# A change to a kernel

A Trainium2 kernel in raw Bass. Each change is traced through the code before it is run; then its result is given, and at the end why.

## The inputs

From the reference program:

~~~python
D_MODEL = 1024
BATCH = 1
SEQ = 1024
DEPTH = 1
HEAD_DIM = 64
MIX_WIDTH = D_MODEL
RWKV_WIDTH = 3 * D_MODEL // 8
LRU_WIDTH = D_MODEL // 4
SBA_WIDTH = MIX_WIDTH - RWKV_WIDTH - LRU_WIDTH
RWKV_HEADS = RWKV_WIDTH // HEAD_DIM
LRU_BLOCKS = LRU_WIDTH // HEAD_DIM
SBA_HEADS = SBA_WIDTH // HEAD_DIM
DECAY_RANK = 64
ICLR_RANK = 64
GATE_RANK = 128
RWKV_GN_EPS = 64e-5
CONV_WIDTH = 4
LRU_C = 8.0
SBA_BLOCK = 128
RWKV_COLS = 3 * RWKV_WIDTH + DECAY_RANK + ICLR_RANK + GATE_RANK
LRU_COLS = 2 * LRU_WIDTH
SBA_COLS = 3 * SBA_WIDTH
IN_COLS = RWKV_COLS + LRU_COLS + SBA_COLS
N_EXPERTS = 16
N_GROUPS = 4
EXPERTS_PER_GROUP = N_EXPERTS // N_GROUPS
TOP_K = 2
D_EXPERT = 512
MOE_BLOCK = 256
ALPHA = (2.0 * DEPTH) ** 0.25
BETA = (8.0 * DEPTH) ** -0.25
LN_EPS = 1e-5
RMS_EPS = 1e-6
kernel_name = 'hymba_rwkv7_rglru_stickbreak_grouped_moe'
~~~

The reference program's inputs, by name, type and shape:

~~~text
x: float32 [1, 1024, 1024]
w_in: float32 [1, 1024, 3072]
shift_mu: float32 [1, 1408]
rwkv_w0: float32 [1, 384]
rwkv_w_up: float32 [1, 64, 384]
rwkv_a0: float32 [1, 384]
rwkv_a_up: float32 [1, 64, 384]
rwkv_g_up: float32 [1, 128, 384]
rwkv_k_k: float32 [1, 384]
rwkv_k_a: float32 [1, 384]
rwkv_r_k: float32 [1, 384]
rwkv_ln_g: float32 [1, 384]
rwkv_ln_b: float32 [1, 384]
lru_conv_w: float32 [1, 4, 256]
lru_conv_b: float32 [1, 256]
lru_wa: float32 [1, 4, 64, 64]
lru_ba: float32 [1, 256]
lru_wx: float32 [1, 4, 64, 64]
lru_bx: float32 [1, 256]
lru_lambda: float32 [1, 256]
lru_norm_g: float32 [1, 256]
sba_norm_g: float32 [1, 384]
w_out: float32 [1, 1024, 1024]
ln1_g: float32 [1, 1024]
ln1_b: float32 [1, 1024]
ln2_g: float32 [1, 1024]
ln2_b: float32 [1, 1024]
router_w: float32 [1024, 16]
router_b: float32 [16]
exp_w_gate: float32 [1, 16, 1024, 512]
exp_w_up: float32 [1, 16, 1024, 512]
exp_w_down: float32 [1, 16, 512, 1024]
~~~

## The kernel

This version passes the check below. Parts that the changes do not touch are left out, as marked.

~~~python
import math
from contextlib import ExitStack
import concourse.bass as bass
from concourse import mybir
F32 = mybir.dt.float32
BF16 = mybir.dt.bfloat16
I32 = mybir.dt.int32
U32 = mybir.dt.uint32
U8 = mybir.dt.uint8
ALU = mybir.AluOpType
ACT = mybir.ActivationFunctionType
AX = mybir.AxisListType
D = 1024
S = 1024
P = 128
NT = S // P
KT = D // P
RW_W, LRU_W, SBA_W = 384, 256, 384
HD = 64
C = 64
NPAIR = RW_W // P
RW_T, LRU_T, SBA_T = 11, 4, 6
RW_END = LRU_T + RW_T
CT = RW_T + LRU_T + SBA_T
V_COL = CT * P
IN_COLS = V_COL + SBA_W
HB = 512
# ... lines 28 to 33 left out
ROWS = S + P
NPE = E_N // 2
MAXR = 2 * S // C + NPE
def wait(e, sem, v):
    if v > 0:
        e.wait_ge(sem, v)
def layer_kernel(nc, t, out):
    ctx = ExitStack()
    with ctx:
        def sb(name, shape, dt=F32):
            return ctx.enter_context(nc.sbuf_tensor(name, shape, dt))
        def sem(name):
            return ctx.enter_context(nc.semaphore(name))
# ... lines 47 to 54 left out
        restart = sb("restart", [P, S], BF16)
# ... lines 56 to 60 left out
        pc = sb("pc", [P, NPAIR, S // C])
        carry = sb("carry", [P, 2])
        RK = sb("RK", [P, RW_T + 6, S])
        RW = RK[:, 0:RW_T, :]
        KB = RK[:, RW_T:RW_T + 6, :]
        YT = sb("YT", [P, KT, S])
        SQ = sb("SQ", [P, 9, S])
        XS = sb("XS", [P, 12, S])
        TT = sb("TT", [P, 3, S])
        SV = SQ[:, 6:9, :].rearrange("p a b -> p (a b)").rearrange("p (n c) -> p n c", c=SBA_W)
# ... lines 71 to 75 left out
        V_MU = vcol(RW_T)
        V_W0, V_A0, V_KK, V_KA, V_RK, V_LNG, V_LNB, V_SG = [vcol(3) for _ in range(8)]
        V_CW, V_CB, V_BA, V_BX, V_LAM, V_LG = vcol(8), vcol(2), vcol(2), vcol(2), vcol(2), vcol(2)
        V_L1G, V_L1B = vcol(KT), vcol(KT)
        V_LAST = nvec[0]
        V_NMU, V_NKA = vcol(RW_T), vcol(3)
        V_C, V_NC, V_L1 = vcol(2), vcol(2), vcol(2)
        assert nvec[0] <= 96
        def v1(i):
            return vec[:, i:i + 1]
        PS = [ctx.enter_context(nc.psum_tensor(f"PS{i}", [P, 2 * HB], F32)) for i in range(4)]
        s_const = sem("consts_loaded")
        s_derived = sem("derived_consts_dve")
# ... lines 89 to 100 stand in the diff
        s_pt, s_pu, s_pw, s_pf = [sem(f"delta_{x}_in_psum") for x in ("inverse", "inverse_transposed", "wy", "fh")]
        s_pj, s_ps = [sem(f"delta_{x}_in_psum") for x in ("jg", "state")]
        s_px = sem("inverse_start_in_psum")
        s_ks = sem("keys_turned_pool")
        s_mk, s_tok, s_zc, s_m1 = [sem(f"delta_{x}") for x in ("products_masked", "rows_copied", "z_copied", "level_copied")]
        s_wy, s_hf, s_jg, s_st, s_so = [sem(f"delta_{x}") for x in ("wy_copied", "fh_added", "jg_copied", "state", "out")]
# ... lines 107 to 116 left out
        s_acc, s_put, s_gc = sem("sums_initialized"), sem("scatter_tokens_picked"), sem("block_gate_picked")
        s_hot, s_idp, s_idx, s_x1d = [sem(x) for x in ("dispatch_one_hots", "tokens_in_psum", "block_tokens", "x1_stored")]
        s_pick = sem("block_tokens_picked")
        s_third = [sem(f"weight_thirds_loaded{k}") for k in range(5)]
        s_xg, s_xgp, s_ta, s_td = sem("block_rows"), sem("block_transposed"), sem("xgT_act"), sem("xgT_dve")
        s_g1, s_u1, s_si, s_hd = sem("gate_in_psum"), sem("up_in_psum"), sem("silu_done"), sem("hidden_done")
# ... lines 123 to 129 stand in the diff
        s_init = sem("identities_set")
        s_tl, s_ul = sem("inverse_level"), sem("inverse_transposed_level")
        s_bz, s_bx, s_bv = sem("z_in_psum"), sem("attn_transposed"), sem("attn_v_in_psum")
        s_bc = sem("attn_carry_kept")
        s_bd, s_ba, s_bt, s_bo = sem("attn_dve"), sem("attn_act"), sem("attnT_copied"), sem("attn_out_copied")
# ... lines 135 to 143 left out
        def proj_sp(e):
            for ct in range(CT):
                if ct >= 4:
                    wait(e, s_pp, ct - 3)
                e.dma_start(XS[:, 8 + ct % 4, :], t["w_in"][ct]).then_inc(s_w[ct % 4], 16)
                if ct == 0:
                    for kt in range(KT):
                        e.dma_start(XS[:, kt, :], t["xT"][kt]).then_inc(s_x[kt], 16)
# ... lines 152 to 170 stand in the diff
                        m = e.matmul(acc[:, half * HB:(half + 1) * HB], XS[:, 8 + n % 4, kt * P:(kt + 1) * P],
                                     XS[:, kt, half * HB:(half + 1) * HB], start=kt == 0, stop=kt == KT - 1)
            else:
                i = n - CT
                if i == 0:
                    for k in range(1, 4):
                        wait(e, s_w[k], 16 * (CT // 4 + 1))
                wv = XS[:, 9:12, :].rearrange("p a b -> p (a b)").rearrange("p (k c) -> p k c", k=KT)
                for kt in range(KT):
                    m = e.matmul(acc[:, 0:SBA_W], XS[:, kt, i * P:(i + 1) * P], wv[:, kt, :],
                                 start=kt == 0, stop=kt == KT - 1)
            m.then_inc(s_pp, 1)
        def proj_act(e, n):
            wait(e, s_pp, n + 1)
            if n < LRU_T:
                e.copy(YT[:, 3 + n, :], PS[n % 2][:, :]).then_inc(s_pe, 1)
            elif n < RW_END:
                r = n - LRU_T
                wait(e, s_derived, 1)
                e.activation(RW[:, r, :], PS[n % 2][:, :], ACT.Identity, scale=v1(V_NMU + r)).then_inc(s_pa, 1)
            elif n < RW_END + NPAIR:
                e.mul(SQ[:, n - RW_END, :], PS[n % 2][:, :], HD ** -0.5).then_inc(s_pe, 1)
            elif n < CT:
                e.copy(SQ[:, n - RW_END, :], PS[n % 2][:, :]).then_inc(s_pe, 1)
            else:
                e.copy(SV[:, n - CT, :], PS[n % 2][:, 0:SBA_W]).then_inc(s_pe, 1)
        def proj_dve(e, r):
            wait(e, s_pa, r + 1)
            e.scalar_tensor_tensor(RW[:, r, 1:S], PS[(r + LRU_T) % 2][:, 0:S - 1], v1(V_MU + r), RW[:, r, 1:S],
                                   ALU.mult, ALU.add).then_inc(s_pd, 1)
# ... lines 201 to 203 left out
        def lru_bufs(u):
            return KB[:, 3 * u, :], KB[:, 3 * u + 1, :], KB[:, 3 * u + 2, :], TT[:, u, :], YT[:, 3 + u, :], YT[:, 5 + u, :]
        def lru_dve(e, u):
            A, B, Cc, Dd, G, X = lru_bufs(u)
            n = [u * LD]
            def step(ins):
                ins.then_inc(s_ld, 1)
                n[0] += 1
# ... lines 212 to 218 stand in the diff
                own()
                step(e.scalar_tensor_tensor(A[:, back:S], X[:, 0:S - back], v1(V_CW + 2 * (3 - back) + u),
                                            A[:, back:S], ALU.mult, ALU.add))
            yield
            wait(e, s_la, u * LA + 1)
            own()
            step(e.tensor_scalar(B, B, 0.044715, 1.0, ALU.mult, ALU.add))
            own()
            step(e.tensor_tensor(B, B, G, ALU.mult))
            wait(e, s_la, u * LA + 2)
            own()
            step(e.scalar_tensor_tensor(G, B, 1.0, G, ALU.add, ALU.mult))
            wait(e, s_la, u * LA + 4)
            own()
            step(e.tensor_tensor(Dd, Dd, A, ALU.mult))
# ... lines 234 to 236 left out
            step(e.tensor_scalar_max(B, B, 2.0 ** -62))
            wait(e, s_la, u * LA + 8)
            own()
            step(e.tensor_tensor(A, X, A, ALU.subtract))
            wait(e, s_la, u * LA + 9)
            own()
            step(e.tensor_tensor(Dd, Dd, A, ALU.mult))
            own()
            step(e.tensor_tensor_scan(A, Cc, Dd, 0.0, ALU.mult, ALU.add))
            own()
            step(e.scalar_tensor_tensor(A, G, 0.5, A, ALU.mult, ALU.mult))
            yield
            wait(e, s_la, u * LA + 12)
            own()
            step(e.scalar_tensor_tensor(G, A, v1(V_LG + u), B, ALU.mult, ALU.mult))
# ... lines 252 to 258 stand in the diff
                wait(e, s_la, u * LA + 1)
                e.activation(B, B, ACT.Tanh, scale=0.7978845608028654).then_inc(s_la, 1)
                wait(e, s_lp, u * LP + 1)
                wait(e, s_la, u * LA + 2)
                e.activation(Cc, PS[2][:, :], ACT.Sigmoid, bias=v1(V_BA + u)).then_inc(s_la, 1)
                wait(e, s_lp, u * LP + 2)
                wait(e, s_la, u * LA + 3)
                e.activation(Dd, PS[3][:, :], ACT.Sigmoid, bias=v1(V_BX + u)).then_inc(s_la, 1)
# ... lines 267 to 269 left out
                e.activation(B, Cc, ACT.Tanh, scale=v1(V_C + u)).then_inc(s_la, 1)
                return
            if part == 2:
                wait(e, s_lp, u * LP + 3)
                wait(e, s_la, u * LA + 10)
                e.activation(B, PS[2][:, :], ACT.Ln, scale=1.0 / HD, bias=consts[:, 0:1]).then_inc(s_la, 1)
                wait(e, s_la, u * LA + 11)
                e.activation(B, B, ACT.Exp, scale=-0.5).then_inc(s_la, 1)
# ... lines 278 to 280 left out
            e.activation(Cc, Cc, ACT.Exp, scale=v1(V_NC + u)).then_inc(s_la, 1)
            wait(e, s_ld, u * LD + 9)
            wait(e, s_la, u * LA + 6)
            e.activation(A, B, ACT.Ln, bias=1.0).then_inc(s_la, 1)
            wait(e, s_la, u * LA + 7)
            e.activation(X, B, ACT.Ln, scale=2.0).then_inc(s_la, 1)
            wait(e, s_ld, u * LD + 10)
            wait(e, s_la, u * LA + 8)
            e.activation(A, A, ACT.Exp, scale=0.5).then_inc(s_la, 1)
            wait(e, s_ld, u * LD + 13)
            wait(e, s_la, u * LA + 9)
            e.activation(B, A, ACT.Square).then_inc(s_la, 1)
        def heads_sum(e, acc, src):
            for half in range(2):
                m = e.matmul(acc[:, half * HB:(half + 1) * HB], head_ones[:, :], src[:, half * HB:(half + 1) * HB],
                             start=True, stop=True)
            return m
        def lru_pe(e, u, part):
            A, B = lru_bufs(u)[0:2]
            if part < 2:
# ... lines 301 to 305 left out
                for half in range(2):
                    for b in range(2):
                        q = slice(b * HD, (b + 1) * HD)
                        m = e.matmul(PS[2 + part][q, half * HB:(half + 1) * HB], lru_w[q, part, u, :],
                                     A[q, half * HB:(half + 1) * HB], start=True, stop=True)
# ... lines 311 to 313 left out
            heads_sum(e, PS[2], B).then_inc(s_lp, 1)
        RD, RA, RP = 14, 8, 4
        def rw_bufs(g):
            T = [TT[:, i, :] for i in range(3)] if g != 1 else [YT[:, 5 + i, :] for i in range(3)]
            return T + [KB[:, g, :], KB[:, 3 + g, :], YT[:, g, :], RW[:, g, :], RW[:, 3 + g, :], RW[:, 6 + g, :]]
        def rw_pre_act(e):
            wait(e, s_pd, RW_T)
            e.activation(RW[0:HD, 9, :], RW[0:HD, 9, :], ACT.Tanh)
            e.activation(RW[:, 10, :], RW[:, 10, :], ACT.Sigmoid).then_inc(s_ra, 1)
        def rw_act(e, g, part):
            T1, T2, T3, K, B, Y, r, k, v = rw_bufs(g)
            a0, d0, p0 = g * RA + 1, g * RD, g * RP
            if part == 0:
# ... lines 327 to 332 left out
                e.activation(T1, PS[2][:, :], ACT.Sigmoid, bias=v1(V_W0 + g)).then_inc(s_ra, 1)
                wait(e, s_rp, p0 + 2)
                wait(e, s_ra, a0 + 1)
                e.activation(T3, PS[3][:, :], ACT.Sigmoid, bias=v1(V_A0 + g)).then_inc(s_ra, 1)
                wait(e, s_ra, a0 + 2)
                e.activation(Y, k, ACT.Square, scale=v1(V_KK + g)).then_inc(s_ra, 1)
                return
            if part == 2:
                wait(e, s_rd, d0 + 7)
                wait(e, s_ra, a0 + 6)
                e.activation(T3, T2, ACT.Exp, scale=-DECAY).then_inc(s_ra, 1)
                wait(e, s_ra, a0 + 7)
                e.activation(T2, T2, ACT.Exp, scale=DECAY).then_inc(s_ra, 1)
                return
            exp_ln(e)
            wait(e, s_rd, d0 + 1)
            wait(e, s_ra, a0 + 3)
            e.activation(Y, Y, ACT.Ln, scale=2.0 ** 16).then_inc(s_ra, 1)
            wait(e, s_ra, a0 + 4)
            e.activation(Y, Y, ACT.Exp, scale=-0.5, bias=consts[:, 1:2]).then_inc(s_ra, 1)
            wait(e, s_rd, d0 + 3)
            wait(e, s_ra, a0 + 5)
            e.activation(T1, T1, ACT.Exp, scale=-DECAY).then_inc(s_ra, 1)
        def rw_dve(e, g):
            T1, T2, T3, K, B, Y, r, k, v = rw_bufs(g)
            a0, d0, p0 = g * RA + 1, g * RD, g * RP
            n = [d0]
# ... lines 360 to 371 left out
            step(e.tensor_tensor(T1, T2, T1, ALU.subtract))
            wait(e, s_ra, a0 + 5)
            own()
            step(e.scalar_tensor_tensor(K, k, v1(V_KK + g), Y, ALU.mult, ALU.mult))
            own()
            step(e.tensor_tensor(B, K, T3, ALU.mult))
            own()
            step(e.tensor_scalar(T3, T3, v1(V_KA + g), v1(V_NKA + g), ALU.mult, ALU.add))
# ... lines 380 to 382 left out
            step(e.scalar_tensor_tensor(Y, r, v1(V_RK + g), k, ALU.mult, ALU.mult))
# ... lines 384 to 393 left out
            step(e.tensor_copy(pc[:, g, :], T3[:, C - 1:S:C]))
            wait(e, s_ra, a0 + 8)
            own()
            step(e.tensor_tensor(B, B, T2, ALU.mult))
            own()
            step(e.tensor_tensor(k, k, T2, ALU.mult))
        def rw_pe(e, g, part):
            T1, T2, T3, K, B, Y, r, k, v = rw_bufs(g)
            a0, d0 = g * RA + 1, g * RD
            if part == 0:
# ... lines 404 to 406 left out
                else:
                    wait(e, s_rd, d0 - RD + 10)
                for rows, acc in ((slice(0, HD), PS[2]), (slice(HD, P), PS[3])):
                    for half in range(2):
                        m = e.matmul(acc[:, half * HB:(half + 1) * HB], w_up[rows, g * P:(g + 1) * P],
                                     RW[rows, 9, half * HB:(half + 1) * HB], start=True, stop=True)
                    m.then_inc(s_rp, 1)
            elif part == 1:
                wait(e, s_ra, a0 + 3)
                heads_sum(e, PS[2], Y).then_inc(s_rp, 1)
            else:
                wait(e, s_rd, d0 + 8)
                heads_sum(e, PS[3], Y).then_inc(s_rp, 1)
        s_iota = sem("iotas_by_pool")
        ip = TT[:, 0, 0:P].bitcast(I32)
        jf = TT[:, 0, P:2 * P].bitcast(I32)
        xr = TT[:, 0, 2 * P:3 * P].bitcast(I32)
        xrf, dff, m1, m2 = [TT[:, 0, (3 + i) * P:(4 + i) * P] for i in range(4)]
# ... lines 425 to 436 left out
        def masks_dve(e):
# ... lines 438 to 444 left out
            for i, x in enumerate((1e-6, 8 * math.log(2.0), 64e-5, 1e-5)):
                ins = e.memset(consts[:, i:i + 1], x)
            step(ins)
            step(e.memset(restart[:, 0:S:C], 0.0))
# ... lines 449 to 456 left out
            step(e.tensor_tensor(dff, jf, ip, ALU.subtract))
# ... lines 458 to 470 left out
            e.tensor_scalar(vec[:, V_NMU:V_NMU + RW_T], vec[:, V_MU:V_MU + RW_T], -1.0, 1.0, ALU.mult, ALU.add)\
                .then_inc(s_derived, 1)
# ... lines 473 to 478 left out
        def lam_act(e):
# ... lines 480 to 483 left out
            e.activation(a, a, ACT.Exp, scale=-1.0).then_inc(s_lamc, 1)
# ... lines 485 to 487 left out
        XF = XS[:, :, :].rearrange("p a b -> p (a b)")
# ... lines 489 to 504 left out
        Eb = [lay(S) for _ in range(2)]
        ATb = [lay(S) for _ in range(2)]
        assert off[0] <= 12 * S
# ... lines 508 to 517 left out
        def mats_pool(e):
            for b in range(NB):
                tk, _ = tile_of(b)
                wait(e, s_rd, RD * NPAIR)
                if b == 0:
                    wait(e, s_pp, CT + NT)
                wait(e, s_pk, 3 * b)
                dec = pc[:, :, 2 * b:2 * b + 2].rearrange("p g (c o) -> p g c o", o=1).broadcast_to([P, NPAIR, 2, C])
                for k, src in enumerate((KB[:, 3:6, tk], RW[:, 3:6, tk])):
                    e.tensor_tensor(BKC[:, k, :, :].rearrange("p g (c t) -> p g c t", c=2),
                                          src.rearrange("p g (c t) -> p g c t", c=2), dec, ALU.mult)
                for g, h, to in ((0, slice(0, P), KS[:, 0, :]), (1, DIAG[0], KS[DIAG[0], 1, :])):
                    ins = e.tensor_copy(to.rearrange("p (c t) -> p c t", c=2),
# ... lines 531 to 555 left out
        def in_quarters(e, acc, product):
            for g, h, n, c, r, q in QUARTERS:
                to, left, right = product(g, h, n, c, r, q)
                ins = e.matmul(acc[to, 3 * n * C:(3 * n + 1) * C], left, right, start=True, stop=True)
# ... lines 560 to 594 left out
        def mats_pe(e, b):
# ... lines 596 to 600 left out
            for g in range(NPAIR):
                for k, left in enumerate((KB[:, 3 + g, :], RW[:, 3 + g, :])):
                    for hh, h in enumerate(DIAG):
                        for c, r in enumerate(DIAG):
                            e.matmul(PS[2 + hh][r, g * 4 * C + k * P:g * 4 * C + (k + 1) * P], left[h, ck[c]],
                                     RK[h, g:g + RW_T + 1:RW_T, ck[c]], start=True, stop=True)
            for g in range(NPAIR):
                for hh, h in enumerate(DIAG):
                    for c, r in enumerate(DIAG):
# ... lines 610 to 618 left out
            def rows(g, bank):
                for k, src in enumerate((KS[:, g, :] if g < 2 else KB[:, g, tk], RW[:, 6 + g, tk], BKC[:, 0, g, :], BKC[:, 1, g, :])):
# ... lines 621 to 664 left out
            for g in range(NPAIR):
                for c, r in enumerate(DIAG):
                    for hh, h in enumerate(DIAG):
# ... lines 668 to 671 left out
            corners = [(c, r, hh, h) for c, r in enumerate(DIAG) for hh, h in enumerate(DIAG)]
# ... lines 673 to 689 left out
        def mats_act(e, b):
            yield
            def rows(g, bank):
                wait(e, s_pk, 3 * b + g + 1)
                e.copy(BUF[:, g, KK:KKC + 1, :], RB(bank).rearrange("p (k c) -> p k c", k=4)).then_inc(s_tok, 1)
            def level(lv):
                wait(e, s_pm, b * NM1 + lv)
                e.copy(blocks(M1), spread(PS[2 + lv % 2])).then_inc(s_m1, 1)
# ... lines 698 to 702 left out
            for lv in range(2, LEVELS):
# ... lines 704 to 707 left out
                if lv == LEVELS - 1:
                    wait(e, s_pz, b + 1)
                    e.copy(BUF[:, :, KZ, :].rearrange("p g (h c) -> p g h c", h=2),
# ... lines 711 to 715 left out
            e.copy(JG[:, :, :], PS[3][:, :].rearrange("p (c x) -> p c x", c=2)[:, :, 0:2 * GC]).then_inc(s_wy, 1)
            yield
            wait(e, s_pj, b + 1)
            e.copy(JG[:, :, :], PS[3][:, :].rearrange("p (c x) -> p c x", c=2)[:, :, 0:2 * GC]).then_inc(s_jg, 1)
            yield
        def mats_dve(e, b):
# ... lines 722 to 734 left out
            for hh, h in enumerate(DIAG):
# ... lines 736 to 763 left out
            e.tensor_tensor(HF[:, :, :, C:P], fh[:, :, :, C:P], RW[:, 0:NPAIR, tk].rearrange("p g (c t) -> p c g t", c=2),
# ... lines 765 to 769 left out
        def side_by_side(mats, piece, beside, e, b, lead=0):
# ... lines 771 to 774 left out
            for k, _ in enumerate(mats(e, b)):
# ... lines 776 to 780 left out
        ITEMS = [(half, g) for half in range(2) for g in range(NPAIR)]
        def item(j):
            half, g = ITEMS[j]
            t = slice(half * HB, (half + 1) * HB)
            return g, t, KB[:, g, t], YT[:, g, t], TT[:, 1, (j % 2) * HB:(j % 2 + 1) * HB], RB(j % 2), RB(2 + j % 2)
# ... lines 786 to 791 left out
        def rnorm_gates(e, j):
            g, t, O, Y, x, bank, squares = item(j)
            wait(e, s_f1d, j + 1)
            e.matmul(bank, g_up[:, g * P:(g + 1) * P], RW[:, 10, t], start=True, stop=True).then_inc(s_fg, 1)
# ... lines 796 to 804 left out
        def rnorm_root(e, j):
            g, t, O, Y, x, bank, squares = item(j)
            wait(e, s_fq, j + 1)
            e.activation(x, squares, ACT.Ln, scale=1.0 / HD, bias=consts[:, 2:3]).then_inc(s_fb, 1)
            wait(e, s_fb, 2 * j + 1)
            e.activation(x, x, ACT.Exp, scale=-0.5).then_inc(s_fb, 1)
# ... lines 811 to 814 left out
        def rnorm_finish(e, j):
# ... lines 816 to 818 left out
            e.scalar_tensor_tensor(O, O, v1(V_LNG + g), x, ALU.mult, ALU.mult).then_inc(s_f2d, 1)
            wait(e, s_f2d, j + 1)
            e.scalar_tensor_tensor(Y, O, v1(V_LNB + g), Y, ALU.add, ALU.add).then_inc(s_f3d, 1)
# ... lines 822 to 824 left out
        Rl = TT[:, 0, :]
# ... lines 826 to 836 left out
        BETA2 = two(TT[:, 1, :])
        carried = [sum(1 + (x[4] - x[3] == P) for x in SPANS[:u] if not x[6]) for u in range(NU + 1)]
        heads = [(hh, slice(hh * HD, (hh + 1) * HD)) for hh in range(2)]
        def sba_pe(e, j):
            step = j % KINDS
            u = j // KINDS - (2, 3, 2, 0, 2)[step]
            if not 0 <= u < NU:
                return
# ... lines 845 to 851 stand in the diff
                    ins = e.matmul(Z[:, hh, 0:w], SQ[h, g, i * P:(i + 1) * P], SQ[h, 3 + g, lo:hi],
                                   start=True, stop=True)
                ins.then_inc(s_bz, 1)
                return
            if step in (0, 2):
                hh = step // 2
# ... lines 858 to 863 left out
            half = (len(tiles) + 1) // 2
# ... lines 865 to 868 left out
            for k in (range(half) if step == 4 else range(half, len(tiles))):
# ... lines 870 to 876 left out
        def sba_turned(e, u, hh):
            if 0 <= u < NU:
# ... lines 879 to 881 left out
                e.copy(AT2[u % 2][:, hh, 0:w], PS[1][:, 0:w]).then_inc(s_bt, 1)
        def sba_act(e, j):
# ... lines 884 to 891 left out
            if step == 2 and last:
                wait(e, s_bv, u + 1)
                e.copy(YT[:, 5 + g, i * P:(i + 1) * P], PS[1][:, HB + (i % 4) * P:HB + (i % 4 + 1) * P])\
                 .then_inc(s_bo, 1)
            if step == 3:
                wait(e, s_bz, u + 1)
                if u == 0:
                    wait(e, s_pp, CT + NT)
                wait(e, s_bx, 2 * (u - 1) if u > 1 else 0)
                e.activation(E2[u % 2][:, :, 0:w], Z[:, :, 0:w], ACT.Sigmoid, scale=-1.0).then_inc(s_ba, 1)
# ... lines 902 to 943 left out
        SN = [(TT[:, 2, :], PS[0]), (TT[:, 1, :], PS[0]), (TT[:, 2, :], PS[1])]
        def snorm_square(e, g):
# ... lines 946 to 950 left out
            e.activation(SN[g][0], YT[:, 5 + g, :], ACT.Square).then_inc(s_ns, 1)
        def snorm_root(e, g):
            x, sums = SN[g]
            wait(e, s_np, g + 1)
            e.activation(x, sums[:, :], ACT.Ln, scale=1.0 / HD, bias=consts[:, 0:1]).then_inc(s_na, 1)
            wait(e, s_na, 2 * g + 1)
            e.activation(x, x, ACT.Exp, scale=-0.5).then_inc(s_na, 1)
        def snorm_pe(e, g):
            x, sums = SN[g]
# ... lines 960 to 962 left out
            heads_sum(e, sums, x).then_inc(s_np, 1)
# ... lines 964 to 984 left out
        def snorm_dve(e, g):
            wait(e, s_na, 2 * g + 2)
            e.scalar_tensor_tensor(YT[:, 5 + g, :], YT[:, 5 + g, :], v1(V_SG + g), SN[g][0], ALU.mult, ALU.mult)\
                .then_inc(s_nd, 1)
        WO = [SQ[:, i, :] for i in (5, 6, 7, 0, 3, 1, 4, 2)]
        XR = [KB[:, i, :] for i in (3, 4, 5, 0, 1, 2)]
        LN1 = [SQ[:, 8, :], TT[:, 2, :]]
        LN2 = [XS[:, 0, :], XS[:, 1, :]]
        X1 = RW[:, 0:NT, :]
        X1T = TT[:, 0, :]
        RX = RW[:, 8:11, :].rearrange("p a b -> p (a b)")
# ... lines 996 to 1001 left out
        rt_w = small(KT * E_N)
        rt_b = small(E_N)
        rt_bias, rt_sums, rt_const = small(KT * E_N), small(2 * E_N), small(2 * E_N)
# ... lines 1005 to 1018 left out
        NORM_D, NORM_A = 6, 3
# ... lines 1020 to 1023 left out
        def out_residual(e, i):
            d0 = NORM_D * i
# ... lines 1026 to 1031 left out
            wait(e, s_n1d, d0 + 1)
            for half in range(2):
                ins = e.bn_stats(st[:, 6 * half:6 * half + 6], x[:, half * HB:(half + 1) * HB])
            ins.then_inc(s_n1d, 1)
            wait(e, s_n1d, d0 + 2)
# ... lines 1037 to 1055 left out
        def out_root_act(e, i):
            m, d0, a0 = mv[:, i, :], NORM_D * i, NORM_A * i
            wait(e, s_n1d, d0 + 3)
            e.activation(m[:, 2:3], m[:, 1:2], ACT.Ln, bias=consts[:, 3:4]).then_inc(s_n1a, 1)
            wait(e, s_n1a, a0 + 1)
            e.activation(m[:, 2:3], m[:, 2:3], ACT.Exp, scale=-0.5).then_inc(s_n1a, 1)
        def out_norm_act(e, i):
            m, d0, a0 = mv[:, i, :], NORM_D * i, NORM_A * i
            wait(e, s_n1d, d0 + 4)
            wait(e, s_n1a, a0 + 2)
            e.activation(X1[:, i, :], XR[i % 6], ACT.Identity, scale=m[:, 2:3], bias=m[:, 3:4]).then_inc(s_n1a, 1)
        def store_x1(e, i):
            wait(e, s_n1d, NORM_D * (i + 1))
            e.dma_start(x1d[i * P:(i + 1) * P, :], X1[:, i, :]).then_inc(s_x1d, 16)
            if i == 0:
                e.dma_start(x1d[S:ROWS, :], X1[:, i, :]).then_inc(s_x1d, 16)
        def mixed_sp(e):
            for k, kts in enumerate(((3, 4), (5, 6))):
                wait(e, s_bz, NU // NPAIR * (k + 1))
                for kt in kts:
                    e.dma_start(WO[kt], t["w_out"][kt]).then_inc(s_wo, 16)
            wait(e, s_bz, NU)
            wait(e, s_bv, NU)
            for kt in (7, 0, 1, 2):
                e.dma_start(WO[kt], t["w_out"][kt]).then_inc(s_wo2, 16)
# ... lines 1081 to 1102 left out
        def out_pe(e, i, halves=range(2), kts=OUT_KT):
            for half in halves:
                for kt in kts:
                    if i == 0 and half == 0 and kt == OUT_KT[0]:
# ... lines 1107 to 1109 left out
                    if i == 0 and half == 0 and kt == 5:
                        wait(e, s_nd, NPAIR - 1)
                    if i == 0 and half == 0 and kt == 7:
                        wait(e, s_nd, NPAIR)
                        wait(e, s_wo2, 16 * 4)
                    if i == 1 and half == 0 and kt == OUT_KT[0]:
                        wait(e, s_na, 2 * NPAIR)
                    if i >= 2 and half == 0 and kt == OUT_KT[0]:
                        wait(e, s_n1d, NORM_D * (i - 2) + 1)
                    if kt == 0:
                        wait(e, s_f4d, NPAIR if i < NT // 2 else 2 * NPAIR)
                    ins = e.matmul(PS[i % 2][:, half * HB:(half + 1) * HB], YT[:, kt, i * P:(i + 1) * P],
                                   WO[kt][:, half * HB:(half + 1) * HB], start=kt == OUT_KT[0], stop=kt == OUT_KT[-1])
                if kts[-1] == OUT_KT[-1] and half == 1:
# ... lines 1124 to 1239 left out
        def x1_transposes(e, i):
# ... lines 1241 to 1244 left out
            for kt in range(KT):
                ins = e.transpose(PS[2][:, kt * P:(kt + 1) * P], XR[i % 6][:, kt * P:(kt + 1) * P], ident[:, :])
# ... lines 1247 to 1249 left out
        def logits_pe(e, i):
# ... lines 1251 to 1253 left out
            for kt in range(KT):
                ins = e.matmul(raw_logits(i), X1T[:, kt * P:(kt + 1) * P], rt_w[:, kt * E_N:(kt + 1) * E_N],
                               start=kt == 0, stop=kt == KT - 1)
            ins.then_inc(s_lg, 1)
        def logits_act(e, i):
            wait(e, s_x1p, i + 1)
            wait(e, s_lg, i)
            e.copy(X1T, PS[2][:, :]).then_inc(s_x1t, 1)
        def router_weights_dve(e):
            by_kt = lambda x: x.rearrange("p (k e) -> p k e", e=E_N)
            wait(e, s_rc, 16 * 4)
            e.tensor_tensor(by_kt(rt_bias), by_kt(rt_w), over(vec[:, V_L1B:V_L1B + KT], E_N), ALU.mult).then_inc(s_rtw, 1)
            e.wait_ge(s_rtw, 1)
            e.tensor_tensor(by_kt(rt_w), by_kt(rt_w), over(vec[:, V_L1G:V_L1G + KT], E_N), ALU.mult).then_inc(s_rtw, 1)
            e.wait_ge(s_rtw, 2)
            for k, x in enumerate((rt_w, rt_bias)):
# ... lines 1270 to 1301 left out
        ahead_of, holds, weighed = [YT[:, 1, P * k:P * (k + 1)] for k in range(3)]
        pos_i, pos_h = [YT[:, 1, P * k:P * (k + 1)].bitcast(I32) for k in (3, 4)]
# ... lines 1304 to 1306 left out
        row_hot = YT[:, 3, :].bitcast(BF16)
        col_hot = YT[:, 4, 0:2 * NT * NCOL].bitcast(BF16).rearrange("p (k v c) -> p k v c", v=2, c=NCOL)
        in_col = YT[:, 4, 2 * NT * NCOL:3 * NT * NCOL].bitcast(BF16).rearrange("p (k c) -> p k c", c=NCOL)
        gate_hot = YT[:, 2, 0:3 * NT * NCOL].bitcast(BF16).rearrange("p (k v c) -> p k v c", v=3, c=NCOL)
        gate_bf = YT[:, 2, 3 * NT * NCOL:3 * NT * NCOL + 3 * NT].bitcast(BF16).rearrange("p (v k) -> p v k", v=3)
        assert roff[0] <= 3 * S
        def te(x):
            return x.rearrange("p (i e) -> p i e", e=E_N)
        def router_pool(e):
# ... lines 1316 to 1334 left out
            e.iota(row_trash, [[0, 1]], base=S + 1, channel_multiplier=1, allow_small_or_imprecise_dtypes=True)\
# ... lines 1336 to 1341 left out
        def router_dve(e):
# ... lines 1343 to 1351 left out
            TTo(te(lg), te(lg), over(c8[0], E_N), ALU.subtract).then_inc(s_qd, 1)
# ... lines 1353 to 1379 left out
            step(TTo(square(pm), square(k16), turned(k16), ALU.subtract))
# ... lines 1381 to 1388 left out
            for k, oh in enumerate((oh1, oh2)):
# ... lines 1390 to 1413 left out
            step(TTo(r_sta, r_end, rounds, ALU.subtract))
# ... lines 1415 to 1445 left out
            step(TTo(gate_rest, both_gates, gate_bf[:, 0, :], ALU.subtract))
            step(e.tensor_copy(gate_bf[:, 1, :], gate_rest))
            step(TTo(gate_rest, gate_rest, gate_bf[:, 1, :], ALU.subtract))
# ... lines 1449 to 1489 left out
        sums = nc.dram_tensor("sums", (ROWS, D), F32).ap()
        flat = lambda x: x.rearrange("p a b -> p (a b)")
        THIRDS = [[[flat(XS[:, 0:4, :])], [flat(SQ[:, 0:4, :])]],
                  [[flat(XS[:, 4:8, :])], [flat(SQ[:, 4:8, :])]],
                  [[flat(XS[:, 8:12, :])], [flat(KB[:, 0:4, :])]],
                  [[flat(RW[:, 0:4, :])], [flat(RW[:, 4:8, :])]],
                  [[flat(KB[:, 4:6, :]), flat(TT[:, 0:2, :])], [flat(YT[:, 5:8, :]), SQ[:, 8, :]]]]
        FIN = [XS[:, 2, :], XS[:, 3, :], *[SQ[:, i, :] for i in range(4)], KB[:, 4, :], KB[:, 5, :]]
        Xg, XgT, Yb = YT[:, 0, :], YT[:, 1, :], YT[:, 4, :]
        Sg, Hh, HhT = YT[:, 2, 0:HB], YT[:, 2, HB:2 * HB], YT[:, 3, 0:HB]
# ... lines 1500 to 1524 left out
        def moe_sp(e):
            for i in range(4, NT):
                store_x1(e, i)
            for i in range(NT):
                wait(e, s_scaled, i + 1)
                e.dma_start(sums[i * P:(i + 1) * P, :], X1[:, i, :]).then_inc(s_acc, 16)
# ... lines 1531 to 1549 left out
            r = table(e, NPE - 1, MAXR, 1)
            e.wait_ge(s_y1, r + 1)
            e.sem_inc(s_tick[0])
            for k in range(2):
                e.dma_start(LN2[k], t["ln"][2 + k:3 + k, :].broadcast_to([P, D])).then_inc(s_l2, 16)
            total = table(e, NPE, MAXR, NPE)
# ... lines 1556 to 1562 stand in the diff
            e.wait_ge(s_idx, 1)
            e.wait_ge(s_x1d, 16 * (NT + 1))
            e.tensor_copy(cur_tok, block_tok[:, 0:1]).then_inc(s_pick, 1)
            e.wait_ge(s_pick, 1)
            e.indirect_dma_start(Xg, None, x1d, bass.IndirectOffsetOnAxis(cur_tok, 0)).then_inc(s_xg, 16)
            wait(e, s_tab, 1)
            total = table(e, NPE, MAXR, NPE)
            e.wait_ge(s_acc, 16 * NT)
            with e.Fori(1, total + 1) as i:
# ... lines 1572 to 1582 left out
                e.indirect_dma_start(sums, bass.IndirectOffsetOnAxis(put_tok, 0), Yb, None, compute_op=ALU.add)\
                 .then_inc(s_ys, 16)
        def xg_transposes(e, half):
            for kt in range(half * KT // 2, (half + 1) * KT // 2):
                ins = e.transpose(PS[1][:, kt * P:(kt + 1) * P], Xg[:, kt * P:(kt + 1) * P], ident[:, :])
            if half == 1:
                ins.then_inc(s_xgp, 1)
        def two_experts(e, acc, rows, n, at, start, stop):
            for k, r in enumerate(DIAG):
                ins = e.matmul(acc[r, :], rows[:, r], third_cols(n, k, at, HB), start=start, stop=stop)
            return ins
        def moe_pe(e):
# ... lines 1595 to 1597 left out
            for half in range(2):
                xg_transposes(e, half)
            e.wait_ge(s_tab, 1)
            def body(i, pair):
# ... lines 1602 to 1606 left out
                for kt in range(KT):
                    ins = two_experts(e, PS[0][:, 0:HB], XgT[:, kt * P:(kt + 1) * P], n, kt * E_F, kt == 0, kt == KT - 1)
                ins.then_inc(s_g1, 1)
                e.wait_ge(s_third[(n + 1) % 5], third_loaded(n + 1))
                for kt in range(KT):
                    ins = two_experts(e, PS[0][:, HB:2 * HB], XgT[:, kt * P:(kt + 1) * P], n + 1, kt * E_F, kt == 0,
                                      kt == KT - 1)
# ... lines 1614 to 1632 left out
                for half in range(2):
                    for f in range(FT):
                        if half == 0 and f == 2:
                            e.wait_ge(s_hta, i + 2)
                        ins = two_experts(e, PS[3][:, half * HB:(half + 1) * HB], HhT[:, f * P:(f + 1) * P], n + 2,
                                          f * D + half * HB, f == 0, f == FT - 1)
# ... lines 1639 to 1642 left out
        def moe_act(e):
# ... lines 1644 to 1646 left out
            e.copy(XgT[:, 0:HB], PS[1][:, 0:HB]).then_inc(s_ta, 1)
            def body(i):
# ... lines 1649 to 1653 left out
                e.copy(HhT[:, 2 * P:4 * P], PS[2][:, HB:HB + 2 * P]).then_inc(s_hta, 1)
                e.wait_ge(s_xgp, i + 3)
                e.copy(XgT[:, 0:HB], PS[1][:, 0:HB]).then_inc(s_ta, 1)
# ... lines 1657 to 1659 left out
                e.activation(Yb[:, 0:HB], PS[3][:, 0:HB], ACT.Copy, scale=cur_gate).then_inc(s_ya, 1)
# ... lines 1661 to 1683 left out
                e.wait_ge(s_y1, i + 2)
                e.wait_ge(s_ys, i * 16 + 16)
                e.tensor_scalar_mul(Yb[:, HB:2 * HB], PS[3][:, HB:2 * HB], cur_gate).then_inc(s_yd, 1)
            with all_rounds(e) as i:
                body(i)
        BY_DVE = 3
# ... lines 1690 to 1696 stand in the diff
            wait(e, s_f1, 2 * i + 1)
# ... lines 1698 to 1704 stand in the diff
            e.mul(m[:, 0:1], m[:, 3:4], 1.0 / D).then_inc(s_f2, 1)
            wait(e, s_f2, 3 * n + 2)
            e.activation(spare, x, ACT.Square, scale=-1.0, bias=m[:, 0:1], accum_out=m[:, 1:2]).then_inc(s_f2, 1)
        def final_root(e, i):
            m = mv[:, i, :]
# ... lines 1710 to 1713 left out
            e.activation(m[:, 2:3], m[:, 1:2], ACT.Ln, scale=1.0 if i < BY_DVE else 1.0 / D, bias=consts[:, 3:4])\
             .then_inc(s_n2a, 1)
            wait(e, s_n2a, 2 * i + 1)
            e.activation(m[:, 2:3], m[:, 2:3], ACT.Exp, scale=-0.5).then_inc(s_n2a, 1)
        def final_apply(e, i):
            x, m = FIN[i], mv[:, i, :]
            wait(e, s_n2a, 2 * (i + 1))
            e.scalar_tensor_tensor(x, x, m[:, 0:1], LN2[0], ALU.subtract, ALU.mult).then_inc(s_f3, 1)
# ... lines 1722 to 1735 left out
        def final_sp(e):
            for i in range(NT):
                wait(e, s_f4, i + 1)
                e.dma_start(out[0, i * P:(i + 1) * P, :], FIN[i]).then_inc(s_out, 16)
            e.wait_ge(s_out, 16 * NT)
        @block.sync
        def _(e):
            proj_sp(e)
            mixed_sp(e)
            moe_sp(e)
            final_sp(e)
# ... lines 1747 to 1752 stand in the diff
        LRU_AT = [LRU_T + 3 * u for u in range(2)]
        RW_AT = [RW_END + 2 * g for g in range(NPAIR)]
        PE_AFTER, ACT_AFTER, LRU_DVE_AFTER = {}, {RW_END - 1: [(rw_pre_act,)]}, {}
        for u, n in enumerate(LRU_AT):
            PE_AFTER[n] = [(lru_pe, u, 0), (lru_pe, u, 1)]
            PE_AFTER[n + 2] = [(lru_pe, u, 2)]
            for part in range(3):
                ACT_AFTER[n + part] = [(lru_act, u, part)]
                LRU_DVE_AFTER[n + part] = u
        for g, n in enumerate(RW_AT):
            for part in range(3):
                late = 2 if part == 2 and n + part >= CT else 0
                PE_AFTER.setdefault(n + part + late, []).append((rw_pe, g, part))
                ACT_AFTER.setdefault(n + part, []).append((rw_act, g, part))
# ... lines 1767 to 1776 stand in the diff
            router_act(e)
            moe_act(e)
            exp_ln(e)
            final_act(e)
# ... lines 1781 to 1795 stand in the diff
                side_by_side(mats_dve, sba_dve, beside_dve, e, b, LEAD)
            after_delta_dve(e)
            router_dve(e)
            moe_dve(e)
# ... lines 1800 to 1809 stand in the diff
            router_pe(e)
            moe_pe(e)
def lay_out(inputs, np):
    f = {k: np.asarray(v) for k, v in inputs.items()}
    tiles = lambda a: a.reshape(-1, P).T
    vecs = [tiles(f[k]) for k in ("shift_mu", "rwkv_w0", "rwkv_a0", "rwkv_k_k", "rwkv_k_a", "rwkv_r_k", "rwkv_ln_g",
                                  "rwkv_ln_b", "sba_norm_g", "lru_conv_w", "lru_conv_b", "lru_ba", "lru_bx",
                                  "lru_lambda", "lru_norm_g", "ln1_g", "ln1_b")]
    w = f["w_in"][0].reshape(KT, P, IN_COLS)
    lru = np.stack([f[k][0].reshape(2, 2, HD, HD) for k in ("lru_wa", "lru_wx")])
    order = [*range(RW_T, RW_END), *range(RW_T), *range(RW_END, CT)]
    a = {
        "x": f["x"][0],
        "xT": f["x"][0].T.reshape(KT, P, S),
        "w_in": w[:, :, :V_COL].reshape(KT, P, CT, P).transpose(2, 1, 0, 3).reshape(CT, P, D)[order],
        "w_v": w[:, :, V_COL:].transpose(1, 0, 2).reshape(P, KT * SBA_W),
# ... lines 1826 to 1828 left out
        "lru_w": lru.transpose(2, 3, 0, 1, 4).reshape(P, 2, 2, HD),
        "w_out": f["w_out"][0].reshape(KT, P, D),
        "ln": np.stack([f[k][0] for k in ("ln1_g", "ln1_b", "ln2_g", "ln2_b")]),
        "router_w": f["router_w"].reshape(KT, P, E_N).transpose(1, 0, 2).reshape(P, KT * E_N),
# ... lines 1833 to 1838 left out
def kernel(**inputs):
# ... lines 1840 to 1846 left out
    out = nc.dram_tensor("out", (1, S, D), F32, kind="ExternalOutput").ap()
# ... lines 1848 to 1850 left out
~~~

## The check

Each version is built for the chip and then run in the instruction-level simulator with its race detector on. The run must end, and the outputs must be finite and agree with the reference within bounds. A version can fail by a data race, a semaphore race, a deadlock, NaN or inf, wrong values, a read of memory that it has not written, or a refusal by the build. The simulator fills memory that was never written with NaN and refuses most reads of bytes that still belong to an earlier tile. The race detector takes semaphore waits and drains, with what follows from them, as order. Queue order serves between TensorE's matmuls and transposes, except in the row-tile case below; on another engine it does not order a compute instruction's write after an earlier compute instruction's read, whatever the distance. It also counts as data races, when nothing orders them, two engines on one PSUM bank and 32-partition quadrant, reads included; two matmuls from different row tiles of one tiling mode into one bank and quadrant; and two Pool instructions in which different Q7 cores both read or both write the same 16 partitions, the cores being counted from each operand's start partition. A wait on an engine's compute instruction covers its earlier compute instructions. Most reads of SBUF or PSUM bytes last written under another tensor's name are refused, padding included.

## Change 1, to the kernel above

~~~diff
--- before.py
+++ after.py
@@ -89,12 +89,14 @@
         s_lamc = sem("lambda_steps_act")
         s_masks = sem("masks_built_pool")
         s_masksd = sem("masks_built_dve")
-        s_x = [sem(f"x_loaded{i}") for i in range(NT)]
+        s_x = [sem(f"x_or_sums_loaded{i}") for i in range(NT)]
         s_w = [sem(f"w_in_loaded{i}") for i in range(4)]
         s_pp = sem("proj_in_psum")
         s_pa = sem("shift_kept_by_act")
         s_pd = sem("shift_done_by_dve")
         s_pe = sem("proj_copied_by_act")
+        s_ts, s_ss = sem("x_sums_dve"), sem("weight_sums_pool")
+        s_mp, s_me, s_md = sem("quarter_products_in_psum"), sem("quarters_copied_act"), sem("quarters_added_dve")
         s_ld, s_la, s_lp = sem("lru_dve"), sem("lru_act"), sem("lru_pe")
         s_rd, s_ra, s_rp = sem("rwkv_dve"), sem("rwkv_act"), sem("rwkv_pe")
         s_pq, s_pk, s_pz, s_pm = [sem(f"delta_{x}_in_psum") for x in ("products", "rows", "z", "level")]
@@ -123,7 +125,6 @@
         s_htp, s_htd, s_y1 = sem("hidden_transposed"), sem("hiddenT_copied"), sem("down_in_psum")
         s_hd2, s_htp2, s_hta = sem("hidden_done_2"), sem("hidden_transposed_2"), sem("hiddenT_copied_2_act")
         s_ya, s_yd, s_ys = sem("y_act"), sem("y_dve"), sem("y_stored")
-        s_gt = [sem(f"sums_loaded{i}") for i in range(NT)]
         s_tick = [sem("sp_passed_wait"), sem("pool_passed_wait")]
         s_l2, s_n2a, s_out, s_scaled = sem("norm2_consts"), sem("norm2_act"), sem("out_stored"), sem("x1_scaled")
         s_f1, s_f2, s_f3, s_f4 = [sem(f"norm2_{x}") for x in ("moments_dve", "moments_act", "times_gain", "plus_bias")]
@@ -152,19 +153,135 @@
             for k in range(1, 4):
                 wait(e, s_pp, CT - 4 + k)
                 e.dma_start(XS[:, 8 + k, :], t["w_v"][:, (k - 1) * S:k * S]).then_inc(s_w[k], 16)
+        FIRST_PAIR, PAIRS, WHOLE = 2, 6, 2
+        XSUM = [SQ[:, 2 * i:2 * i + 2, :].rearrange("p a b -> p (a b)").rearrange("p (k c) -> p k c", k=4) for i in range(4)]
+        XQ = {(j, k): XS[:, 4 * j:4 * j + 4, k * HB:(k + 1) * HB] for j in range(2) for k in range(2)}
+        WSUM = YT[:, 0:3, :].rearrange("p a b -> p (a b)").rearrange("p (s i c) -> p s i c", s=2, i=3)
+        def weights_of(p):
+            n = FIRST_PAIR + 2 * p
+            a, b = [XS[:, 8 + (n + i) % 4, :] for i in range(2)]
+            s1, s2, s4 = [WSUM[:, p % 2, i, :] for i in range(3)]
+            return n, a[:, 0:HB], a[:, HB:S], b[:, 0:HB], b[:, HB:S], s1, s2, s4
+        def pair_rows(p):
+            n = FIRST_PAIR + 2 * p
+            return (YT[:, 3 + n, :], YT[:, 4 + n, :]) if n < LRU_T else (YT[:, 7, :], TT[:, 2, :])
+        def x_sums(e):
+            for kt in range(KT):
+                wait(e, s_x[kt], 16)
+            e.tensor_tensor(XSUM[0], XQ[0, 1], XQ[0, 0], ALU.subtract).then_inc(s_ts, 1)
+            wait(e, s_ts, 1)
+            e.tensor_tensor(XSUM[1], XQ[1, 1], XSUM[0], ALU.subtract).then_inc(s_ts, 1)
+            e.tensor_tensor(XSUM[2], XQ[1, 1], XQ[0, 1], ALU.subtract).then_inc(s_ts, 1)
+            wait(e, s_ts, 2)
+            e.tensor_tensor(XSUM[3], XQ[1, 0], XSUM[1], ALU.subtract).then_inc(s_ts, 1)
+        def weight_sums(e, p):
+            n, a1, a2, b1, b2, s1, s2, s4 = weights_of(p)
+            for i in range(2):
+                wait(e, s_w[(n + i) % 4], 16 * ((n + i) // 4 + 1))
+            if p >= 2:
+                wait(e, s_pp, n - 2)
+            e.tensor_tensor(s1, b1, b2, ALU.add).then_inc(s_ss, 1)
+            wait(e, s_ss, 4 * p + 1)
+            e.tensor_tensor(s2, s1, a1, ALU.subtract).then_inc(s_ss, 1)
+            wait(e, s_ss, 4 * p + 2)
+            e.tensor_tensor(b1, a1, b1, ALU.subtract).then_inc(s_ss, 1)
+            e.tensor_tensor(s4, a2, s2, ALU.subtract).then_inc(s_ss, 1)
+        def quarter(p, i):
+            q = 7 * p + i
+            return PS[q // 2 % 2][:, q % 2 * HB:(q % 2 + 1) * HB]
+        def pair_pe(e, p, after):
+            n, a1, a2, b1, b2, s1, s2, s4 = weights_of(p)
+            def product(i, left, right):
+                for k in range(4):
+                    m = e.matmul(quarter(p, i), left[:, k * P:(k + 1) * P], right[:, k, :], start=k == 0, stop=k == 3)
+                return m
+            wait(e, s_pe, 1)
+            wait(e, s_md, 7 * (p - 1) + 3)
+            for i in range(2):
+                wait(e, s_w[(n + i) % 4], 16 * ((n + i) // 4 + 1))
+            product(0, a1, XQ[0, 0]).then_inc(s_mp, 1)
+            wait(e, s_ts, 4)
+            wait(e, s_ss, 4 * (p + 1))
+            wait(e, s_md, 7 * (p - 1) + 5)
+            product(1, s2, XSUM[1]).then_inc(s_mp, 1)
+            after(n)
+            wait(e, s_pe, 2)
+            wait(e, s_md, 7 * (p - 1) + 6)
+            product(2, a2, XQ[1, 0]).then_inc(s_mp, 1)
+            wait(e, s_md, 7 * p)
+            product(3, b1, XSUM[2]).then_inc(s_mp, 1)
+            after(n + 1)
+            wait(e, s_me, p + 1)
+            product(4, s1, XSUM[0]).then_inc(s_mp, 1)
+            wait(e, s_md, 7 * p + 1)
+            product(5, b2, XSUM[3]).then_inc(s_pp, 1)
+            wait(e, s_md, 7 * p + 2)
+            product(6, s4, XQ[1, 1]).then_inc(s_pp, 1)
+        def pair_act(e, p, after):
+            n, r = FIRST_PAIR + 2 * p, FIRST_PAIR + 2 * p - LRU_T
+            A, B = pair_rows(p)
+            wait(e, s_mp, 5 * p + 1)
+            wait(e, s_pd, r)
+            e.copy(A[:, 0:HB], quarter(p, 0)).then_inc(s_me, 1)
+            after(n)
+            after(n + 1)
+            if r >= 0:
+                wait(e, s_derived, 1)
+                wait(e, s_md, 7 * (p + 1))
+                for i, x in enumerate((A, B)):
+                    e.activation(RW[:, r + i, :], x, ACT.Identity, scale=v1(V_NMU + r + i)).then_inc(s_pa, 1)
+        def pair_dve(e, p, after):
+            n, r = FIRST_PAIR + 2 * p, FIRST_PAIR + 2 * p - LRU_T
+            A, B = pair_rows(p)
+            d0 = 7 * p
+            def add(to, i, other):
+                e.tensor_tensor(to, quarter(p, i), other, ALU.add).then_inc(s_md, 1)
+            after(n)
+            wait(e, s_me, p + 1)
+            wait(e, s_mp, 5 * p + 2)
+            add(A[:, HB:S], 1, A[:, 0:HB])
+            wait(e, s_mp, 5 * p + 3)
+            wait(e, s_md, d0 + 1)
+            add(A[:, 0:HB], 2, A[:, 0:HB])
+            wait(e, s_mp, 5 * p + 4)
+            wait(e, s_pd, r)
+            add(B[:, 0:HB], 3, A[:, HB:S])
+            wait(e, s_mp, 5 * p + 5)
+            wait(e, s_md, d0 + 3)
+            add(B[:, HB:S], 4, B[:, 0:HB])
+            add(A[:, HB:S], 4, A[:, HB:S])
+            after(n + 1)
+            wait(e, s_pp, n + 1)
+            wait(e, s_md, d0 + 5)
+            add(B[:, 0:HB], 5, B[:, 0:HB])
+            wait(e, s_pp, n + 2)
+            add(A[:, HB:S], 6, A[:, HB:S])
+            if r >= 0:
+                for i, x in enumerate((A, B)):
+                    wait(e, s_pa, r + i + 1)
+                    e.scalar_tensor_tensor(RW[:, r + i, 1:S], x[:, 0:S - 1], v1(V_MU + r + i), RW[:, r + i, 1:S],
+                                           ALU.mult, ALU.add).then_inc(s_pd, 1)
+        def pair_at(n):
+            p = (n - FIRST_PAIR) // 2
+            return p if (n - FIRST_PAIR) % 2 == 0 and 0 <= p < PAIRS else None
+        def paired(n):
+            return FIRST_PAIR <= n < FIRST_PAIR + 2 * PAIRS
         def proj_free(e, n):
-            if n >= 2:
-                m = n - 2
-                if LRU_T <= m < RW_END:
-                    wait(e, s_pd, m - LRU_T + 1)
-                else:
-                    wait(e, s_pe, m + 1 if m < LRU_T else m - RW_T + 1)
+            m = n - 2
+            if paired(m):
+                wait(e, s_md, 7 * PAIRS - 1)
+            elif LRU_T <= m < RW_END:
+                wait(e, s_pd, m - LRU_T + 1)
+            elif m >= RW_END:
+                wait(e, s_pe, m - RW_END + WHOLE + 1)
         def proj_pe(e, n):
             proj_free(e, n)
             acc = PS[n % 2]
             if n < CT:
                 wait(e, s_w[n % 4], 16 * (n // 4 + 1))
                 for half in range(2):
+                    if half and paired(n - 2):
+                        wait(e, s_md, 7 * PAIRS)
                     for kt in range(KT):
                         if n == 0 and half == 0:
                             wait(e, s_x[kt], 16)
@@ -212,7 +329,8 @@
                 return n[0]
             def own():
                 wait(e, s_ld, n[0])
-            wait(e, s_pe, LRU_T)
+            wait(e, s_pe, WHOLE)
+            wait(e, s_md, 7)
             own()
             step(e.tensor_scalar(A, X, v1(V_CW + 2 * 3 + u), v1(V_CB + u), ALU.mult, ALU.add))
             for back in range(1, 4):
@@ -252,7 +370,8 @@
         def lru_act(e, u, part):
             A, B, Cc, Dd, G, X = lru_bufs(u)
             if part == 0:
-                wait(e, s_pe, LRU_T)
+                wait(e, s_pe, WHOLE)
+                wait(e, s_md, 7)
                 wait(e, s_la, u * LA + 0)
                 e.activation(B, G, ACT.Square).then_inc(s_la, 1)
                 wait(e, s_ld, u * LD + 6)
@@ -845,7 +964,7 @@
             n, g, i, lo, hi, first, last = SPANS[u]
             tiles = range(lo // P, hi // P)
             if step == 3:
-                wait(e, s_pe, LRU_T + SBA_T + NT)
+                wait(e, s_pe, WHOLE + SBA_T + NT)
                 wait(e, s_ba, BA * u)
                 w = hi - lo
                 for hh, h in heads:
@@ -1556,7 +1675,7 @@
             e.wait_ge(s_ys, total * 16 + 16)
             e.sem_inc(s_tick[0])
             for i in range(NT):
-                e.dma_start(FIN[i], sums[i * P:(i + 1) * P, :]).then_inc(s_gt[i], 16)
+                e.dma_start(FIN[i], sums[i * P:(i + 1) * P, :]).then_inc(s_x[i], 16)
         def moe_pool(e):
             e.wait_ge(s_scaled, 1)
             e.dma_start(sums[S:ROWS, :], X1[:, 0, :]).then_inc(s_ys, 16)
@@ -1690,7 +1809,7 @@
         spare = SQ[:, 4, :]
         def final_moments_dve(e, i):
             x, st, m = FIN[i], stats[:, i % 2, :], mv[:, i, :]
-            wait(e, s_gt[i], 16)
+            wait(e, s_x[i], 32)
             for half in range(2):
                 ins = e.bn_stats(st[:, 6 * half:6 * half + 6], x[:, half * HB:(half + 1) * HB])
             ins.then_inc(s_f1, 1)
@@ -1698,7 +1817,7 @@
             e.bn_aggr(m[:, 0:2], st).then_inc(s_f1, 1)
         def final_moments_act(e, i):
             x, m, n = FIN[i], mv[:, i, :], i - BY_DVE
-            wait(e, s_gt[i], 16)
+            wait(e, s_x[i], 32)
             wait(e, s_f2, 3 * n)
             e.activation(spare, x, ACT.Identity, accum_out=m[:, 3:4]).then_inc(s_f2, 1)
             wait(e, s_f2, 3 * n + 1)
@@ -1747,6 +1866,8 @@
         @block.gpsimd
         def _(e):
             masks_pool(e)
+            for p in range(PAIRS):
+                weight_sums(e, p)
             mats_pool(e)
             router_pool(e)
             moe_pool(e)
@@ -1767,10 +1888,15 @@
         @block.scalar
         def _(e):
             lam_act(e)
-            for n in range(CT + NT):
-                proj_act(e, n)
+            def after(n):
                 for f, *args in ACT_AFTER.get(n, ()):
                     f(e, *args)
+            for n in range(CT + NT):
+                if pair_at(n) is not None:
+                    pair_act(e, pair_at(n), after)
+                elif not paired(n):
+                    proj_act(e, n)
+                    after(n)
             for b in range(NB):
                 side_by_side(mats_act, sba_act, beside_act, e, b)
             after_delta_act(e)
@@ -1781,15 +1907,19 @@
         @block.vector
         def _(e):
             masks_dve(e)
+            x_sums(e)
             lru = [lru_dve(e, u) for u in range(2)]
-            next(lru[0])
-            for r in range(RW_T):
+            def after(n):
+                if n == LRU_AT[0]:
+                    next(lru[0])
+                if n == LRU_AT[0] + 2:
+                    next(lru[1])
+                if n in LRU_DVE_AFTER:
+                    next(lru[LRU_DVE_AFTER[n]], None)
+            for p in range(PAIRS):
+                pair_dve(e, p, after)
+            for r in range(FIRST_PAIR + 2 * PAIRS - LRU_T, RW_T):
                 proj_dve(e, r)
-                u = LRU_DVE_AFTER.get(r + LRU_T)
-                if u is not None:
-                    next(lru[u], None)
-                    if u == 0 and r + LRU_T == LRU_AT[0] + 2:
-                        next(lru[1])
             for g in range(NPAIR):
                 rw_dve(e, g)
             for b in range(NB):
@@ -1800,10 +1930,15 @@
             final_dve(e)
         @block.tensor
         def _(e):
-            for n in range(CT + NT):
-                proj_pe(e, n)
+            def after(n):
                 for f, *args in PE_AFTER.get(n, ()):
                     f(e, *args)
+            for n in range(CT + NT):
+                if pair_at(n) is not None:
+                    pair_pe(e, pair_at(n), after)
+                elif not paired(n):
+                    proj_pe(e, n)
+                    after(n)
             for b in range(NB):
                 side_by_side(mats_pe, sba_pe, beside_pe, e, b)
             after_delta_pe(e)
~~~

### Trace

1. The hunks in order.
- Semaphores: `s_x` is renamed; `s_ts, s_ss, s_mp, s_me, s_md` are new; `s_gt` is dropped.
- Projection: tiles 2..13 become six pairs of seven quarter products. They use XSUM in SQ[0..7], WSUM in YT[0..2], rows YT[5]/YT[6] or YT[7]/TT[2], and PS[0]/PS[1] by half. `proj_free` is rewritten.
- `lru_dve`, `lru_act`: the start wait becomes `s_pe` WHOLE and `s_md` 7. `sba_pe`: the count is now WHOLE + SBA_T + NT.
- Final loads and moments: `s_x[i]` to 32.
- Pool runs `weight_sums`; ACT, DVE and PE run pair bodies with an `after` callback. On DVE, `after` reorders the `next(lru[...])` calls.

2. Algebra. T1 = X01-X00, T2 = X11-T1, T3 = X11-X01, XSUM[3] = X10-T2. S1 = b1+b2, S2 = S1-a1, S3 = a1-b1 (stored in b1), S4 = a2-S2. The adds give A lo = P0+P2, A hi = P0+P1+P4+P6, B lo = P0+P1+P3+P5, B hi = P0+P1+P3+P4. This is Winograd's scheme with the sign of P5 folded into XSUM[3]. The values are right.

3. Do the quarters collide in PSUM? q = 7p+i, and the bank is q mod 4 of PS[0], PS[1]. For p=0 the banks are 0,1,2,3,0,1,2. Product 4 waits `s_me` p+1 (ACT read product 0), product 5 waits md 1, product 6 waits md 2. For p=1, q=7..13: product 0 follows product 3 of the last pair (md 3 waited), product 1 follows product 4 (two readers, md 5 waited), product 2 follows product 5 (md 6), product 3 follows product 6 (md 7). At the end, tile 14 takes banks 0 and 1, last used by q=40 and q=41; `s_md` 41, then 42 before half 1, covers them. Each write follows the last reader of its bank.

4. Are the weights freed too soon? `s_pp` n+1 comes with product 5, after a's products 0 and 2 and after PE has waited `s_ss` 4(p+1), so Pool has read a. Tile n+4 may then load. b needs n+2, after product 5 read b2. WSUM slot p%2 waits `s_pp` n-2, which is product 6 of pair p-2: for p=2, n=6, value 4. Pool writes b1 in place after `s_ss` 4p+2, which covers the earlier read of b1. The weight side is ordered.

5. Is a row buffer overwritten early? YT[7] and TT[2] serve pairs 1..5. ACT's copy for pair p waits `s_pd` r, and the last `s_pd` of pair p-1 follows DVE's read, which followed ACT's through `s_pa`. DVE's write of A hi comes after `s_me` p+1, so it inherits that; B lo waits `s_pd` r itself. These rows are protected. What the omitted mask and lambda lines put in YT or SQ is not shown.

6. Counts. `s_pe`: two whole copies, six SBA, eight v. Tile 17 has m=15 and waits 3, the third copy, which is SQ[0]. The final `s_x` value of 32 is 16 + 16, and the second load is issued long after every early wait. Both agree.

7. Now the DVE generator order. The removed loop ran `next(lru[u], None)` and only then, at u == 0 and tile 6, `next(lru[1])`. The new `after` has `if n == LRU_AT[0] + 2: next(lru[1])` ahead of `next(lru[LRU_DVE_AFTER[n]], None)`. Does the start of lru[1] depend on the end of lru[0]?
The generator begins with `n = [u * LD]`, and `own()` is `wait(e, s_ld, n[0])`. So lru[1] waits for `s_ld` at LD before its first step. The steps of one unit are: convolution 1 + 3 = 4; B, B*G, G, Dd, making 8; max 9; A 10; Dd 11; scan 12; A 13; and G 14 after the `yield`. ACT's waits for 9, 10 and 13 match this numbering. LD is on an omitted line, but every unit-1 wait is offset by it and the generator ends at step 14, so 14 is the only value that matches the printed steps.

8. Run it. LRU_AT = [4, 7].
- p=1, `after(4)`: convolution of unit 0 (4 steps), then the next segment.
- p=1, `after(5)`: one more segment.
- p=2, `after(6)`: `next(lru[1])` first.
The two printed yields are after the convolution and after step 13. Lines 234 to 236 lie between steps 8 and 9; the wait for ACT's tanh and an `own()` belong there, and a third line could be a yield. Both cases are followed.

9. With a yield there: after `after(5)`, exactly 13 steps of unit 0 are issued. At `after(6)` DVE meets `own()` for unit 1, a wait for `s_ld` >= 14. Step 14 is the G multiply, in the segment that the very next line of `after` would issue on the same queue. Only DVE steps raise `s_ld`. The wait can never be met.

10. Without a yield there: `after(4)` runs to step 13, and `after(5)` runs the last segment, which waits `s_la` 12. ACT's part 2 is in `after(6)` of `pair_act` 2, behind `wait(e, s_md, 7 * (p + 1))` = 14 at the end of `pair_act` 1. At that point DVE has added 12 of 14: the adds for products 5 and 6 come after `after(n + 1)`. ACT waits for DVE and DVE for ACT. This case stops too, so the omitted line does not decide.

11. Is anything met earlier that would be a different failure? Through p=1 with the yield: PE's `after(4)` needs the convolution, which DVE issues before its adds, after `s_pe` 2 and `s_md` 7. ACT copies product 0, then runs LRU parts 0 and 1. DVE's segment at `after(5)` feeds part 1's waits for 9 and 10. ACT then gets md 14, and `s_pd` 2 follows. Pair 1 completes, and ACT and PE enter pair 2. ACT can reach la 12; PE then waits for md that DVE never gives.

12. Operands. Pool's weight sums are all SBUF with both inputs at partition 0, so no PSUM rule is met. DVE's `add` takes one PSUM input and one SBUF input; the PSUM page of the Trainium skill allows at most one PSUM tensor input on that engine. Each quarter is 512 fp32, one bank. Every XSUM and WSUM block is written before PE's `s_ts` 4 and `s_ss` waits.

13. Weighing. The arithmetic, the bank cycling and the buffer reuse close. The swapped order in DVE's `after` leaves `s_ld` at 13 against a wait for 14 on the engine that must supply it, on every schedule. No race is found before that point. The forecast is a deadlock in pair 2, with DVE stuck and ACT, PE, Pool and SP stalling behind it.

Verdict before the run: it deadlocks (chance of passing: 4 in 100).

### Result

The version deadlocked.

~~~text
DeadlockException: Deadlock detected!
simulate(): machine quiescent with 9 timeline(s) still parked — deadlock:
  Core 0: DVE waits for an instruction of its own.
  The program has branches, so an instruction said to be still to come may never run.
  Core 0: DVE is stuck at I-2712 (TensorScalarPtr, kernel.py:335): lru_dve (Sem126) is 13 and must be >= 14. DVE I-2712 (TensorScalarPtr, kernel.py:335) would add 1, but DVE is stuck at it; 14 more instructions would add to it.
  Core 0: PL is stuck at I-1173 (EventSemaphore, just before kernel.py:183): w_in_loaded2 (Sem115) is 32 and must be >= 48. SP I-77 (DMACopy, kernel.py:149) would add 16, but SP is stuck at it; 3 more instructions would add to it.
  Core 0: SP is stuck at I-77 (DMACopy, kernel.py:149): proj_in_psum (Sem117) is 6 and must be >= 7. PE I-4517 (Matmult, kernel.py:196) would add 1, but comes 16 instructions after I-4499, where PE is stuck; 22 more instructions would add to it.
  Core 0: ACT is stuck at I-1473 (EventSemaphore, just before kernel.py:379): lru_dve (Sem126) is 13 and must be >= 20. DVE I-2712 (TensorScalarPtr, kernel.py:335) would add 1, but DVE is stuck at it; 14 more instructions would add to it.
  Core 0: PE is stuck at I-4499 (EventSemaphore, just before kernel.py:428): lru_dve (Sem126) is 13 and must be >= 18. DVE I-2712 (TensorScalarPtr, kernel.py:335) would ad
~~~

## Trying a fix

Steps 7 to 9 found this fault: in the message `lru_dve` is `s_ld`, DVE's 13 against 14 is unit 1's first `own()`, and the 13 and 20 on ACT's line follow from it. The PE line is cut. Unit 0 must finish before `next(lru[1])`.

~~~diff
--- before.py
+++ after.py
@@ -1913,8 +1913,8 @@
                 if n == LRU_AT[0]:
                     next(lru[0])
+                if n in LRU_DVE_AFTER:
+                    next(lru[LRU_DVE_AFTER[n]], None)
                 if n == LRU_AT[0] + 2:
                     next(lru[1])
-                if n in LRU_DVE_AFTER:
-                    next(lru[LRU_DVE_AFTER[n]], None)
             for p in range(PAIRS):
                 pair_dve(e, p, after)
~~~

Unit 0's step 14 needs `s_la` 12, which ACT and PE reach without further adds of pair 2. Then unit 1's convolution lifts `s_ld` to 18, which releases PE at `after(7)`; DVE's next segment gives ACT its 20. Pairs 3 to 5 and the tail were traced without a cycle. No count changes. The remaining risk is a race in later pairs, or one on left-out mask lines sharing YT, SQ or TT, hidden so far. Chance of passing: 85 in 100.

The patched version passed the check.

The pass confirms that moving those two lines is enough in the simulator, though the patched version was not run on a chip. It cures the fault: step 14 is issued ahead of the wait that needs it, and the resume order is that of the removed loop. The seven-product pairs stay as they were. The printed code shows no second place to mend.

## Why change 1 failed

A queue blocked on a wait cannot reach an increment that stands behind it on the same queue. That rule comes from the code and the message; the Trainium skill's PSUM page calls VectorE's queue strict FIFO, so a chip would hang too (not run). Before the change, the removed loop resumed unit 0's last segment before it called `next(lru[1])`.

The trace in hindsight. Steps 7 to 9 decided it. Step 11 is false in "PE then waits for md that DVE never gives". In pair 2 PE's md waits ahead of `after(7)` are 10, 12, 13 and 14, all met by the 14 adds done, and those for 15 and 16 come only after it; PE stops in `after(7)`, where `lru_dve` must be 18, which is 14 + 4.

Steps 8 and 10 rested on left-out lines. DVE's stop at unit 1's first step, with the count at 13, bears out a third yield, so step 10's branch does not occur. LD, inferred in step 7, is confirmed as 14 by ACT's 20. Step 5 left unseen mask buffers open; the patched version's pass finds no fault there in the simulator.

To carry over. Where only one queue raises a semaphore, count the increments that stand ahead of each wait for it on that queue, and check that no such wait asks for more. A changed order of resuming generators that share one cumulative semaphore can move a wait ahead of its increment.
